# A change to a kernel

A Trainium2 kernel in raw Bass. Each change is traced through the code before it is run; then its result is given, and at the end why.

## The inputs

From the reference program:

~~~python
D_MODEL = 1024
BATCH = 1
SEQ = 1024
DEPTH = 2
DEC_BATCH = 1
DEC_SEQ = 256
PAST_LEN = 128
N_MIXERS = 2
N_CONV_LAYERS = (DEPTH + 1) // 2
N_ATTN_LAYERS = DEPTH // 2
CONV_WIDTH = 31
N_HEADS = 16
HEAD_DIM = D_MODEL // N_HEADS
N_KV_HEADS = 4
GROUP = N_HEADS // N_KV_HEADS
WINDOW = 128
BLOCK = 128
D_FF = 2752
FFN_CONV_WIDTH = 3
LN_EPS = 1e-5
NEG_BIG = -1e30
DEEPNORM_ALPHA = (2.0 * DEPTH) ** 0.25
DEEPNORM_BETA = (8.0 * DEPTH) ** -0.25
kernel_name = "hybrid_conformer_swa_convffn_encoder"
_drawn_inputs = setup_inputs
def setup_inputs(seed: int = 0) -> dict:
    key = jax.random.key(seed)
    ks = jax.random.split(key, 32)
    D, F, KVD = D_MODEL, D_FF, N_KV_HEADS * HEAD_DIM
    nA, nB = N_CONV_LAYERS, N_ATTN_LAYERS
    def nrm(k, shape, scale):
        return jax.random.normal(k, shape, jnp.float32) * scale
    def gain(k, shape):
        return 1.0 + nrm(k, shape, 0.02)
    beta = DEEPNORM_BETA
    w_k = nrm(ks[10], (nB, D, KVD), D ** -0.5)
    w_v = nrm(ks[11], (nB, D, KVD), D ** -0.5 * beta)
    return {
        "x_prompt": nrm(ks[0], (BATCH, SEQ, D), 1.0),
        "x_sample": nrm(ks[1], (DEC_BATCH, DEC_SEQ, D), 1.0),
        "conv_w_pw1": nrm(ks[2], (nA, D, 2 * D), D ** -0.5),
        "conv_b_pw1": nrm(ks[3], (nA, 2 * D), 0.02),
        "conv_w_dw": nrm(ks[4], (nA, CONV_WIDTH, D), CONV_WIDTH ** -0.5),
        "conv_b_dw": nrm(ks[5], (nA, D), 0.02),
        "conv_norm_g": gain(ks[6], (nA, D)),
        "conv_norm_b": nrm(ks[7], (nA, D), 0.02),
        "conv_w_pw2": nrm(ks[8], (nA, D, D), D ** -0.5 * beta),
        "conv_b_pw2": nrm(ks[9], (nA, D), 0.02),
        "attn_w_q": nrm(ks[12], (nB, D, N_HEADS * HEAD_DIM), D ** -0.5),
        "attn_w_kv": jnp.concatenate([w_k, w_v], axis=-1),
        "attn_w_o": nrm(ks[13], (nB, N_HEADS * HEAD_DIM, D), D ** -0.5 * beta),
        "attn_sink": nrm(ks[14], (nB, N_HEADS), 0.5),
        "ffn_w_up": nrm(ks[15], (DEPTH, D, 2 * F), D ** -0.5),
        "ffn_w_dw": nrm(ks[16], (DEPTH, FFN_CONV_WIDTH, 2 * F), FFN_CONV_WIDTH ** -0.5),
        "ffn_b_dw": nrm(ks[17], (DEPTH, 2 * F), 0.02),
        "ffn_w_down": nrm(ks[18], (DEPTH, F, D), F ** -0.5 * beta),
        "ln_mix_g": gain(ks[19], (DEPTH, D)),
        "ln_mix_b": nrm(ks[20], (DEPTH, D), 0.02),
        "ln_ffn_g": gain(ks[21], (DEPTH, D)),
        "ln_ffn_b": nrm(ks[22], (DEPTH, D), 0.02),
    }
def setup_inputs(seed=0):
    import zlib
    import numpy as np
    out = dict(_drawn_inputs(seed))
    spreads = {}
    factors = {'conv_b_pw1': 8.0,
     'conv_b_dw': 6.591,
     'conv_norm_g': 22.647,
     'conv_norm_b': 24.206,
     'conv_b_pw2': 21.607,
     'attn_sink': 8.0,
     'ffn_b_dw': 6.666}
    for name, (base, spread) in spreads.items():
        noise = np.random.default_rng([zlib.crc32(name.encode()), seed]).standard_normal(out[name].shape)
        drawn = base * np.exp(spread * noise) if base else spread * noise
        out[name] = __import__('jax').numpy.asarray(drawn.astype(out[name].dtype))
    for name, factor in factors.items():
        out[name] = (out[name] * factor).astype(out[name].dtype)
    return out
~~~

## The kernel

This version passes the check below. Parts that the changes do not touch are left out, as marked.

~~~python
from contextlib import ExitStack
import concourse.bass as bass
from concourse import mybir
F32 = mybir.dt.float32
F32R = mybir.dt.float32r
I32 = mybir.dt.int32
ALU = mybir.AluOpType
ACT = mybir.ActivationFunctionType
AX_X = mybir.AxisListType.X
P = 128
HALF = 512
RAW = 4
RING = 8
class Count:
# ... lines 15 to 23 left out
    def rounds(self, engine, count, body, per_round):
        body(0, True)
        before = self.n
# ... lines 27 to 31 left out
def trunk(nc, w, out_prompt, out_sample, residual_dram):
    D = w["x_prompt"].shape[2]
    S0, S1 = w["x_prompt"].shape[1], w["x_sample"].shape[1]
    T = S0 + S1
    TT = T // P
    KT = D // P
    T0 = S0 // P
# ... lines 39 to 56 left out
    CHUNKS = [(0, HALF), (HALF, HALF), (S0, S1)]
    assert S0 == 2 * HALF and S1 <= HALF and FR == 64 and D == 2 * HALF and HD == 64
# ... lines 59 to 63 left out
    assert 2 * PAIRS_F + 1 == FT and FT % 2 == 1
    H_STEPS = FT + 1
    H_RING = 4
    UNIT = 2
    B_PW1 = 0
# ... lines 69 to 75 stand in the diff
    N_FFN = N_UP + N_DOWN_PIECES
    RAWS_UP = 4 * FT + 2
# ... lines 78 to 85 left out
    FFN_BASE = [B_FFN0, B_FFN1]
    RAW_BASE = [B_FFN0, B_FFN1 - FEWER]
    N_RAWS = N_PIECES - 2 * FEWER
    with ExitStack() as ctx:
        def sb(name, shape, dt=F32, where=ctx):
            return where.enter_context(nc.sbuf_tensor(name, shape, dt))
# ... lines 92 to 105 left out
        with ExitStack() as a:
            gain_end = sb("gain_rows_end", [P, D], where=a)
            shift_end = sb("shift_rows_end", [P, D], where=a)
# ... lines 109 to 148 left out
        mv = sb("mean_var", [P, TT, 2])
# ... lines 150 to 207 left out
        turned = sem("tile_turned")
        turned_hi = sem("turned_hi")
        turned_lo = sem("turned_lo")
# ... lines 211 to 227 left out
        std_ready = sem("std_ready")
        conv_var = sem("conv_variances_ready")
        conv_std = sem("conv_deviations_ready")
        var_ready = sem("var_ready")
        gains_landed = sem("gains_landed")
        bias_landed = sem("bias_landed")
        ln_ready = sem("ln_ready")
        out_gained = sem("out_gained")
        inverse_ready = sem("inverse_ready")
        out_normed = sem("out_normed")
        out_ready = sem("out_ready")
# ... lines 239 to 273 left out
        down_kept = sem("ffn_down_kept")
# ... lines 275 to 300 left out
        DOWN = []
        for phase, name in enumerate(PHASES):
            m_all = range(PAIRS_F)
            h_of = {"p2": [("h", 2 * m + 1, 0) for m in m_all], "p1": [("h", 2 * m, 0) for m in m_all],
                    "p4": [("h", 2 * m + 1, HALF) for m in m_all], "p5": [("s", m, 0) for m in m_all],
                    "p6": [("s", m, 1) for m in m_all], "p7": [("s", m, 2) for m in m_all],
                    "p3": [("s", m, 3) for m in m_all], "e22": []}[name]
            w_of = {"p2": [("w", 2 * m + 1, 0) for m in m_all], "p1": [("w", 2 * m, 0) for m in m_all],
                    "p3": [("w", 2 * m + 1, 1) for m in m_all], "p5": [("t", m, 0) for m in m_all],
                    "p6": [("t", m, 1) for m in m_all], "p7": [("t", m, 2) for m in m_all],
                    "p4": [("t", m, 3) for m in m_all], "e22": []}[name]
            if name in ("p2", "p4", "e22", "p3"):
                t0, n = {"p2": (0, 0), "p4": (HALF, 0), "e22": (HALF, 1), "p3": (0, 1)}[name]
                h_of += [("h", f, t0) for f in (FT - 1, FT)]
                w_of += [("w", f, n) for f in (FT - 1, FT)]
# ... lines 316 to 332 stand in the diff
            return min(N_DOWN_PIECES, first_piece(i - 3) + 8) if i >= 4 else (3, 5, 6, 8)[i]
        def pieces_of(i):
            return range(pieces_by(i - 1) if i else 0, pieces_by(i))
# ... lines 336 to 357 left out
        for layer in range(DEPTH):
# ... lines 359 to 437 left out
        def _(sp):
# ... lines 439 to 488 left out
            def ffn_pieces(layer):
# ... lines 490 to 512 left out
                for i in range(H_ALL):
# ... lines 514 to 519 left out
                    if i >= H_RING:
                        sp.wait_ge(h_low, H_ALL * layer + i - H_RING + 1)
# ... lines 522 to 527 left out
                        sp.wait_ge(s_stored[v], 16 * PAIRS_F * (layer + 1))
                        source = s_dram[f, v]
# ... lines 530 to 537 stand in the diff
            def down_weight_sums(layer, f):
                down, done, t0 = w["ffn_w_down"][layer], 16 * PAIRS_F * layer, 4 * PAIRS_F * layer
# ... lines 540 to 555 left out
                else:
                    sp.wait_ge(tsum_ready, t0 + 4 * m + 3)
                    sp.dma_start(t_dram[m, 0], wst[0][:]).then_inc(w_stored[0], 16)
                    sp.dma_start(t_dram[m, 2], wst[1][:]).then_inc(w_stored[1], 16)
# ... lines 560 to 568 stand in the diff
                column_piece(raw_of(B_KV + j), w["attn_w_kv"][0], KVD, j, n=2, width=KVD)
            for j in range(4):
# ... lines 571 to 577 left out
            for n in range(2):
                for k in range(KT):
                    r = raw_of(B_O + n * KT + k)
                    slot_free(r)
                    for s in range(2):
                        sp.dma_start(raw[s * HD:(s + 1) * HD, r % RAW, :],
# ... lines 584 to 591 stand in the diff
        HALVES = (slice(0, HD), slice(HD, P))
        MOVED_FROM = (HALVES[1], HALVES[0])
        ROW = S0 + PAD + S1
        EARLY = 4
# ... lines 596 to 605 left out
        TILES_TO = [(c0 + n) // P for c0, n in CHUNKS]
        def last_diag(j):
            where = slice(None), j // TILES_TO[0], cols(j % TILES_TO[0])
# ... lines 609 to 611 left out
        assert (LAST_PAIRS - 1) // TILES_TO[0] < LAST_ROW
        last_glu = [part[:].rearrange("p k t -> p (k t)")[:, LAST_ROW * XW:LAST_ROW * XW + WIDE] for part in (XH, XL)]
        N_PROJ = 2 * TT
# ... lines 615 to 621 stand in the diff
            out = []
            for item in text.split(","):
                what, j = item.split()
                out.append((what, tuple(int(v) for v in j.split(".")) if "." in j else int(j)))
# ... lines 626 to 630 left out
        TAIL_ORDER_V = steps("add 0, add 1, add 2, stats 8, add 3, norm 8, stats 9, low 8, norm 9, low 9")
        @block.gpsimd
        def _(pool):
            step = Count()
            pool.memset(ident[:], 0.0).then_inc(pool_step, step.one())
            pool.wait_ge(pool_step, step.now())
            pool.affine_select(out=ident[:], in_=ident[:], compare_op=ALU.not_equal, fill=1.0, base=0,
                               pattern=[[-1, P]], channel_multiplier=1).then_inc(consts_ready, 1)
            pool.memset(eps[:, 0:1], EPS).then_inc(pool_step, step.one())
# ... lines 640 to 647 left out
            def split_low(p, hi_value):
                pool.wait_ge(piece_hi, hi_value)
                pool.tensor_tensor(WL[:, ring(p), :], raw[:, raw_of(p) % RAW, :], WH[:, ring(p), :].bitcast(F32),
                                   ALU.subtract).then_inc(piece_split, 1)
            pool.iota(dist_i[:], pattern=[[-1, 3 * P]], base=P, channel_multiplier=1).then_inc(pool_step, step.one())
            pool.wait_ge(pool_step, step.now())
            pool.tensor_copy(dist[:], dist_i[:]).then_inc(pool_step, step.one())
            pool.wait_ge(pool_step, step.now())
            pool.affine_select(out=dist[:], in_=dist[:], compare_op=ALU.is_ge, fill=FAR, base=0,
                               pattern=[[1, 3 * P]], channel_multiplier=-1).then_inc(pool_step, step.one())
            pool.wait_ge(pool_step, step.now())
# ... lines 659 to 675 left out
            def normalise_part(i, half):
                pool.wait_ge(recip_ready, 2 * i + half + 1)
                for s in range(by_vector(i, half).stop, (half + 1) * HALF_HEADS):
                    part = probs_of(i)[:, s, score_columns(ATT[i][0])]
                    ins = pool.tensor_scalar(part, part, srec[:, i % 4, s:s + 1], None, ALU.mult)
                ins.then_inc(probs_ready_pool, 1)
            def low(p, source):
                pool.wait_ge(piece_hi, p + 1)
                pool.tensor_tensor(WL[:, ring(p), :], source, WH[:, ring(p), :].bitcast(F32), ALU.subtract
# ... lines 685 to 687 left out
            def first_row_sum(layer, j):
                pool.wait_ge(res_stored[j], 16 * (RES_FFN + 2 * layer))
                pool.wait_ge(cell_turned, CELLS * layer + 2 * j + 2)
# ... lines 691 to 697 stand in the diff
                pool.wait_ge(halves_summed, 4 * layer + j + 1)
                pool.tensor_tensor(a11, a21, a11, ALU.subtract).then_inc(s2_ready, 1)
            def row_sum_3(layer, j):
                pool.wait_ge(cell_turned, CELLS * layer + 8 + j + 1)
                pool.wait_ge(s2_ready, 4 * layer + j + 1)
                pool.tensor_tensor(y[:, j, 0:HALF], y[:, j + 4, HALF:D], y[:, j, 0:HALF], ALU.subtract
                                   ).then_inc(s3_ready, 1)
            def row_sum_4(layer, j):
                pool.wait_ge(s1_ready, 4 * layer + j + 1)
                pool.wait_ge(halves_summed, 4 * layer + j + 1)
                pool.tensor_tensor(y[:, j, HALF:D], y[:, j, HALF:D], y[:, j + 4, 0:HALF], ALU.subtract
# ... lines 709 to 711 left out
            def s3(layer, m):
# ... lines 713 to 719 left out
                pool.tensor_tensor(s3_rows[:], a11, a21, ALU.subtract).then_inc(hsum_ready, 1)
            def s1(layer, m):
# ... lines 722 to 725 left out
                pool.tensor_tensor(a21, a21, a22, ALU.add).then_inc(hsum_ready, 1)
            def s2(layer, m):
                a11, a12, a21, a22 = h_halves(m)
                pool.wait_ge(hsum_ready, 4 * (PAIRS_F * layer + m) + 2)
                pool.tensor_tensor(a11, a21, a11, ALU.subtract).then_inc(hsum_ready, 1)
            def s4(layer, m):
# ... lines 732 to 734 left out
                pool.tensor_tensor(a12, a12, a11, ALU.subtract).then_inc(hsum_ready, 1)
            def t1(layer, m):
# ... lines 737 to 740 left out
                pool.tensor_tensor(b11, b12, b11, ALU.subtract).then_inc(tsum_ready, 1)
            def t3(layer, m):
# ... lines 743 to 746 left out
                pool.tensor_tensor(b12, b22, b12, ALU.subtract).then_inc(tsum_ready, 1)
            def t2(layer, m):
# ... lines 749 to 751 left out
                pool.tensor_tensor(b22, b22, b11, ALU.subtract).then_inc(tsum_ready, 1)
            def t4(layer, m):
# ... lines 754 to 757 left out
                pool.tensor_tensor(b21, b21, t2_rows, ALU.subtract).then_inc(tsum_ready, 1)
            def ffn(layer):
# ... lines 760 to 781 left out
                for f in range(1, FT + 1):
                    m = (f - 2) // 2
                    sums = {} if f == 1 else {1: s3, 3: t1, 5: t3, 6: t2} if f % 2 == 0 else {1: s1, 2: s2, 4: s4, 6: t4}
                    for j in range(ROLES):
                        if f < FT:
                            role_low(layer, f, j)
                        elif j < 3:
# ... lines 789 to 791 left out
                        if j in sums:
# ... lines 793 to 807 stand in the diff
            stretch(B_Q, B_O)
# ... lines 809 to 811 left out
            pool.wait_ge(probs_turned, 2 * KEYS_TO[LAST_UNITS])
# ... lines 813 to 820 stand in the diff
            def product(out, left, right, first, last, uses=0, more=False):
# ... lines 822 to 834 left out
                return WH[:, s, c], WL[:, s, c]
# ... lines 836 to 845 stand in the diff
                    for j in range(4):
                        mm = pe.transpose(bank[TURN_BANK[use][t] + half][:, cols(j)],
                                          y[:, t, cols(4 * half + j)], ident[:])
                    mm.then_inc(turned, 1)
            def turn_cell(layer, c):
                tile, half, _, _, _ = cell(c)
# ... lines 852 to 858 stand in the diff
                elif CELL_BANK[c] in (2, 3):
# ... lines 860 to 863 left out
            def turn_x(t):
                pe.wait_ge(x_landed[t], 16)
                turn_tile(0, t)
            pe.wait_ge(consts_ready, 2)
            for t in range(TILES_TO[0]):
                turn_x(t)
            def turn_tables():
                pe.wait_ge(consts_ready, 3)
                pe.wait_ge(tables_landed, 16 * N_TABLE_DMAS)
                pe.wait_ge(turned_lo, 2 * TILES_TO[1])
# ... lines 874 to 949 left out
            def pw1_round(i, first):
                for c in range(2):
                    for ch, (c0, n) in enumerate(CHUNKS):
                        s = 3 * c + ch
                        if first and c == 0:
                            pe.wait_ge(turned_lo, 2 * TILES_TO[ch])
# ... lines 956 to 984 left out
            for t in range(2, TT):
                if t in TILES_TO[:2]:
                    pe.wait_ge(conv_done, KT + 1 + TILES_TO.index(t))
# ... lines 988 to 991 left out
            def projection_bank(use, n, t):
                if n == 0:
                    if t >= 8:
                        pe.wait_ge(proj_kept, N_PROJ * use + t - 7)
                    return bank[t % 8]
                pe.wait_ge(proj_kept, N_PROJ * use + (t + 3 if t < 4 else TT + t - 3))
# ... lines 998 to 1006 left out
            def out_projection(base, use):
# ... lines 1008 to 1020 left out
                for t in range(TT - 2):
                    for k in range(KT):
                        project(base, use, 1, k, t)
                    if 2 <= t < 6:
                        if t == 2:
                            pe.wait_ge(proj_kept, N_PROJ * use + TT)
# ... lines 1027 to 1033 left out
            def ffn(layer):
# ... lines 1035 to 1049 left out
                def sections(f):
# ... lines 1051 to 1053 left out
                    kept, summed, first = kept0 + 4 * f, summed0 + 3 * f, f == 0
# ... lines 1055 to 1061 left out
                    def p1():
                        pe.wait_ge(piece_split, p + 2)
                        if f >= 2:
                            pe.wait_ge(up_kept, kept - 4)
# ... lines 1066 to 1075 left out
                    def p2():
# ... lines 1077 to 1084 left out
                    def p6():
                        pe.wait_ge(piece_split, p + 4)
                        pe.wait_ge(up_kept, kept + 1)
# ... lines 1088 to 1090 left out
                    def p7():
# ... lines 1092 to 1097 left out
                    def p5():
                        pe.wait_ge(piece_split, p + 6)
                        pe.wait_ge(up_kept, kept + 2)
# ... lines 1101 to 1103 left out
                    def p4():
                        pe.wait_ge(piece_split, p + 7)
                        pe.wait_ge(up_kept, kept + 3)
# ... lines 1107 to 1109 left out
                    def p3():
# ... lines 1111 to 1138 left out
                def down_bank_free(phase, j):
                    same = [q for q in range(phase) if PHASE_BANKS[q] == PHASE_BANKS[phase]]
                    if same:
                        pe.wait_ge(down_kept, N_DOWN * layer + 4 * same[-1] + j + 1)
# ... lines 1143 to 1164 left out
                def down_step(i):
                    phase, h_from, w_from, first, final = DOWN[i]
                    _, hi, lo = h_slot(i)
                    p = base + N_UP + i
                    pe.wait_ge(h_low, H_ALL * layer + i + 1)
                    pe.wait_ge(piece_split, p + 1)
                    weights = WH[:, ring(p), :], WL[:, ring(p), :]
                    for j in range(4):
                        out = bank[PHASE_BANKS[phase][j]][:]
                        if first:
                            down_bank_free(phase, j)
                        if w_from[:2] != ("w", FT):
                            mm = product(out, (hi[:, cols(j)], lo[:, cols(j)]), weights,
                                         first and not PHASE_GOES_ON[phase],
                                         final or h_from[:2] == ("h", FT - 1), uses=j == 3,
                                         more=PHASE_GOES_ON[phase])
# ... lines 1181 to 1184 left out
                    if not final:
# ... lines 1186 to 1192 stand in the diff
                    _, hi, lo = h_slot(i)
                    pe.wait_ge(h_low, H_ALL * layer + i + 1)
                    for n in range(2):
# ... lines 1196 to 1198 left out
                        for t in range(2):
                            out = bank[SMP_BANKS[2 * n + t]][:]
# ... lines 1201 to 1208 left out
                for f in range(FT):
# ... lines 1210 to 1219 stand in the diff
                        sample_step(i - N_BLOCK)
# ... lines 1221 to 1246 left out
            pe.wait_ge(down_kept, 4 * len(PHASES))
            for what, j in END_ORDER:
# ... lines 1249 to 1255 stand in the diff
                        v_projection(j)
# ... lines 1257 to 1324 left out
        def _(act):
# ... lines 1326 to 1332 left out
            def load_gains(ln, where=(gain[:], shift[:])):
                for rows, vec in zip(where, norm_vectors(ln)):
                    vec = vec.to_broadcast([P, D])
                    if len(rows.shape) == 3:
# ... lines 1337 to 1348 stand in the diff
            load_x(0, 2)
            act.wait_ge(raw_landed[1], 16)
            load_x(2, 4)
            x_high(0, 0)
            x_high(0, 1)
            act.wait_ge(raw_landed[3], 16)
            load_x(4, 7)
            x_high(0, 2)
            x_high(0, 3)
            load_x(7, TT)
            for t in range(4, TT):
                x_high(0, t)
# ... lines 1361 to 1435 left out
            def conv_deviation(t0, t1):
                act.wait_ge(conv_var, t1)
                act.activation(std[:, t0:t1], mv[:, t0:t1, 1], ACT.Sqrt, bias=eps[:, 0:1]).then_inc(conv_std, 1)
# ... lines 1439 to 1470 left out
            conv_deviation(EARLY, TT)
# ... lines 1472 to 1482 left out
            def ffn(layer):
                base, r0, mix, use = FFN_BASE[layer], RAW_BASE[layer], 2 * layer, 2 * layer + 1
                x0, y0, w0, s0 = UPS_X * layer, UPS_Y * layer, UPS_W * layer, UPS_S * layer
# ... lines 1486 to 1498 stand in the diff
                    for c in range(first, first + 4):
# ... lines 1500 to 1517 left out
                def h_part(i):
                    rows, n = h_shape(i)
                    landed_raw, hi, _ = h_slot(i)
                    act.wait_ge(h_landed[i % H_RING], 16 * (layer * len(range(i % H_RING, H_ALL, H_RING)) + i // H_RING + 1))
# ... lines 1522 to 1524 left out
                def next_high(f, j):
# ... lines 1526 to 1531 left out
                    elif j == 2:
# ... lines 1533 to 1541 left out
                def keep(out, source):
                    act.activation(out, source, ACT.Copy).then_inc(up_kept, 1)
# ... lines 1544 to 1550 stand in the diff
                    keep(gate[:, HALF:S0], bank[f % 2][:])
                def keep_p7(f):
# ... lines 1553 to 1690 left out
                silu(FT)
# ... lines 1692 to 1698 stand in the diff
                        for part in range(4):
# ... lines 1700 to 1705 left out
                        load_gains(use, GAIN_ROWS[use])
                    if tile_at(i - 1) is not None:
                        deviation(use, tile_at(i - 1))
# ... lines 1709 to 1724 stand in the diff
            def keep(out, n, scale=1.0):
# ... lines 1726 to 1729 left out
            for what, j in END_ORDER_S:
                if what == "dev":
                    deviation(1, j)
                elif what == "high":
                    x_high(1, j)
                    store_residual(j)
                elif what == "k":
# ... lines 1737 to 1793 left out
            last_tiles = range(8, TT)
# ... lines 1795 to 1802 stand in the diff
            def norm_stats(ln, t, written):
# ... lines 1804 to 1808 left out
                dve.bn_aggr(mv[:, t, :], stats[:, t % 2, :, :]).then_inc(var_ready, 1)
            def norm_apply(ln, t, between=lambda: None):
                second = ln % 2 == 0 and t >= T0
                gain_row, shift_row = (gain_end[:], shift_end[:]) if second else GAIN_ROWS[ln]
                tile = y[:, t, :]
# ... lines 1814 to 1824 stand in the diff
                                         op0=ALU.mult, op1=ALU.add).then_inc(ln_ready, 1)
# ... lines 1826 to 1832 stand in the diff
            for t in range(TT):
                x_low(0, t)
# ... lines 1835 to 1843 left out
            dve.tensor_tensor(ident_half[:], ident[:, HALVES[0]], ident[:, HALVES[1]], ALU.add).then_inc(tab_kept, 1)
# ... lines 1845 to 1861 left out
            dve.tensor_tensor(last_lo[:], last_tab[:], last_hi[:].bitcast(F32), ALU.subtract).then_inc(tab_kept, 1)
# ... lines 1863 to 1869 left out
            def conv_taps(c, i, between=lambda: None):
# ... lines 1871 to 1874 left out
                dve.tensor_tensor(parts[0][0], parts[0][0], moved[:, parts[0][1]], ALU.add).then_inc(vec_step, vs.one())
                dve.tensor_tensor(parts[1][0], parts[1][0], moved[:, parts[1][1]], ALU.add).then_inc(moved_added, 1)
# ... lines 1877 to 1899 left out
            def conv_round(i, first, last=False):
                for c in range(2):
                    if not first:
                        dve.wait_ge(conv_done, i * 2 + c - 1)
                    for ch, (c0, n) in enumerate(CHUNKS):
                        s = 3 * c + ch
                        dve.wait_ge(sig_ready, i * 6 + s + 1)
                        dve.scalar_tensor_tensor(
# ... lines 1908 to 1910 left out
                            op0=ALU.add, op1=ALU.mult).then_inc(glu_done, 1)
# ... lines 1912 to 1923 left out
            def conv_stats(t):
# ... lines 1925 to 1929 left out
                dve.bn_aggr(mv[:, t, :], stats[:, t % 2, :, :]).then_inc(conv_var, 1)
# ... lines 1931 to 1936 left out
            def silu_low(b, k):
                c0, n = CHUNKS[b]
                dve.wait_ge(silu_hi, KT * b + k + 1)
                dve.tensor_tensor(XL[:, k, c0:c0 + n], act_out[b][:, k, :], XH[:, k, c0:c0 + n].bitcast(F32),
                                  ALU.subtract).then_inc(silu_lo, 1)
            def conv_norm(t):
                dve.tensor_scalar(normed[:, t, :], normed[:, t, :], mv[:, t, 0:1], rstd[:, t:t + 1],
                                  ALU.subtract, ALU.mult).then_inc(cn_ready, 1)
# ... lines 1945 to 1961 left out
            def ffn(layer):
                use, mix, base, r0 = layer, 2 * layer, FFN_BASE[layer], RAW_BASE[layer]
# ... lines 1964 to 1966 left out
                def add(n, t):
                    m, half = n * TT + t, slice(n * HALF, (n + 1) * HALF)
                    dve.wait_ge(proj_done, N_PROJ * use + m + 1)
# ... lines 1970 to 1974 left out
                def cell_low(c):
                    _, _, into, k, at = cell(c)
                    dve.wait_ge(cell_hi, CELLS * layer + c + 1)
                    dve.tensor_tensor(into[1][:, k, at], bank[CELL_BANK[c]][:].rearrange("p (k t) -> p k t", t=P),
                                      into[0][:, k, at].bitcast(F32), ALU.subtract).then_inc(cell_lo, 1)
# ... lines 1980 to 1982 left out
                def weight_sums(f, between=lambda: None):
# ... lines 1984 to 1988 left out
                    dve.tensor_tensor(b11, b12, b11, ALU.subtract).then_inc(t_ready, 1)
                    dve.wait_ge(raw_landed[(r + 3) % RAW], landed(r + 3))
                    dve.wait_ge(t_ready, sums + 1)
                    dve.tensor_tensor(t2_sum[:], b22, b11, ALU.subtract).then_inc(t_ready, 1)
                    between()
                    dve.tensor_tensor(b12, b22, b12, ALU.subtract).then_inc(t_ready, 1)
# ... lines 1995 to 1997 left out
                    dve.tensor_tensor(b21, b21, t2_sum[:], ALU.subtract).then_inc(t_ready, 1)
                def rest_weight_sum():
# ... lines 2000 to 2003 left out
                    dve.tensor_tensor(b1, b2, b1, ALU.subtract).then_inc(t_ready, 1)
                def sum_bank(rows, b):
                    dve.tensor_tensor(rows, rows, b[:], ALU.add).then_inc(up_summed, 1)
# ... lines 2007 to 2046 left out
                def hidden(f):
# ... lines 2048 to 2052 left out
                    dve.scalar_tensor_tensor(out=up_out[f % 2][0:rows, :], in0=gate_out[0:rows, :], scalar=1.0 / ALPHA,
                                             in1=up_out[f % 2][0:rows, :], op0=ALU.mult, op1=ALU.mult).then_inc(ffn_prod, 1)
                def h_part(i):
                    rows, n = h_shape(i)
                    landed_raw, hi, lo = h_slot(i)
                    dve.wait_ge(h_high, H_ALL * layer + i + 1)
                    out = lo[:, 0:n] if rows == P else hi[FR:P, 0:n]
                    dve.tensor_tensor(out, landed_raw[0:rows, 0:n], hi[0:rows, 0:n].bitcast(F32), ALU.subtract
                                      ).then_inc(h_low, 1)
                def add_down(t, n, b, done):
# ... lines 2063 to 2065 left out
                    dve.tensor_tensor(y[:, t, half], y[:, t, half], bank[b][:], ALU.add).then_inc(down_kept, 1)
                def add_phase(phase):
                    t0, n = PHASE_SUMS[phase]
                    for j in range(4):
                        add_down(t0 + j, n, PHASE_BANKS[phase][j], 4 * phase + j + 1)
# ... lines 2071 to 2086 stand in the diff
                    if use == 0:
                        dve.wait_ge(bias_landed, 16)
                        dve.scalar_tensor_tensor(out=y[:, t, :], in0=y[:, t, :], scalar=ALPHA,
                                                 in1=pw2_bias[:], op0=ALU.mult, op1=ALU.add
                                                 ).then_inc(vec_step, vs.one())
                        dve.wait_ge(vec_step, vs.now())
                    add(0, t)
                    if use == 0 and t == 3:
                        for k in range(KT):
                            silu_low(2, k)
                for t in range(T0):
                    add_and_stats(t)
                    norm_apply(mix, t, (lambda: (cell_low(2 * t - 2), cell_low(2 * t - 1))) if 1 <= t <= 4 else lambda: None)
# ... lines 2100 to 2141 left out
                h_part(3)
# ... lines 2143 to 2163 stand in the diff
                            add_sample(j)
                        elif what == "stats":
                            down_stats(j)
                        elif what == "norm":
                            norm_apply(1, j)
                        else:
                            x_low(1, j)
                else:
# ... lines 2172 to 2174 left out
                    out_gain(8)
                    add_sample(3)
                    down_stats(9)
                    out_inverse(8)
# ... lines 2179 to 2213 left out
            def heads_low(i):
# ... lines 2215 to 2217 left out
                dve.tensor_tensor(XL[where], bank[AV_BANKS[i % 2]][:].rearrange("p (k t) -> p k t", t=P),
                                  XH[where].bitcast(F32), ALU.subtract).then_inc(av_lo, 1)
# ... lines 2220 to 2227 left out
            dve.tensor_scalar(sink_neg[:], sink[:], -1.0, None, ALU.mult).then_inc(vec_step, vs.one())
# ... lines 2229 to 2277 left out
~~~

## The check

Each version is built for the chip and then run in the instruction-level simulator with its race detector on. The run must end, and the outputs must be finite and agree with the reference within bounds. A version can fail by a data race, a semaphore race, a deadlock, NaN or inf, wrong values, a read of memory that it has not written, or a refusal by the build. The simulator fills memory that was never written with NaN and refuses most reads of bytes that still belong to an earlier tile.

## Change 1, to the kernel above

~~~diff
--- before.py
+++ after.py
@@ -69,7 +69,8 @@
     B_PW2 = B_PW1 + 2 * KT * UNIT
     B_FFN0 = B_PW2 + 2 * KT
     N_UP = ROLES * FT + 3
-    PHASES = ("p2", "p7", "p1", "p4", "p6", "e22", "p5", "p3")
+    PHASES = ("p2", "e22", "p1", "p6", "p5", "p3", "p7", "p4")
+    A_PHASES = ("p2", "p1", "p6", "p5", "p3")
     N_BLOCK = 7 * PAIRS_F + 8
     H_ALL = N_BLOCK + H_STEPS
     N_DOWN_PIECES = N_BLOCK + 2 * H_STEPS
@@ -316,17 +317,18 @@
             for q, (h_from, w_from) in enumerate(zip(h_of, w_of)):
                 DOWN.append((phase, h_from, w_from, q == 0, q == len(h_of) - 1))
         assert len(DOWN) == N_BLOCK
-        A_BANKS, B_BANKS, SMP_BANKS = (4, 3, 2, 0), (7, 5, 1, 6), (5, 1, 4, 0)
-        PHASE_BANKS = [A_BANKS if name in ("p2", "p1", "p6", "p5", "p3") else B_BANKS for name in PHASES]
+        A_BANKS, B_BANKS, SMP_BANKS = (4, 3, 2, 0), (7, 5, 1, 6), (4, 0, 5, 1)
+        PHASE_BANKS = [A_BANKS if name in A_PHASES else B_BANKS for name in PHASES]
         PHASE_GOES_ON = [name in ("p4", "p6", "p5", "p3") for name in PHASES]
         PHASE_SUMS = [{"p2": (0, 0), "p1": (0, 0), "p7": (4, 1), "p4": (4, 0), "p6": (4, 0), "e22": (4, 1),
                        "p5": (4, 1), "p3": (0, 1)}[name] for name in PHASES]
         PHASE_END = [max(i for i in range(N_BLOCK) if DOWN[i][0] == phase) for phase in range(len(PHASES))]
         N_DOWN = 4 * len(PHASES) + 4
-        LN_ORDER = [4, 5, 6, 7, 0, 1, 2, 3, 8, 9]
-        LN_STEP = [69, 72, 75, 78, 82, 85, 88, 91]
-        def position(ln, t):
-            return LN_ORDER.index(t) if ln % 2 else t
+        END_A, END_B = PHASE_END[PHASES.index("p3")], PHASE_END[PHASES.index("p4")]
+        LN_STEP = [END_A + 3 + 5 * t for t in range(4)] + [END_B + 2 + 4 * t for t in range(4)]
+        LN_BESIDE = len(LN_STEP)
+        LN_FROM = {0: 0, 2: TT + TT - LN_BESIDE}
+        assert LN_STEP[-1] + 8 < H_ALL
         def first_piece(i):
             return min(i, N_BLOCK) + 2 * max(i - N_BLOCK, 0)
         def pieces_by(i):
@@ -530,8 +532,8 @@
                     sp.dma_start(h_slot(i)[0][0:rows, 0:n], source).then_inc(h_landed[i % H_RING], 16)
                     if i == H_RING - 1:
                         store_last_weight_sum(layer, PAIRS_F)
-                    if layer == 1 and i - 7 in LN_STEP:
-                        store_out(LN_STEP.index(i - 7))
+                    if layer == 1 and i - 9 in LN_STEP:
+                        store_out(LN_STEP.index(i - 9))
             def store_last_weight_sum(layer, m):
                 sp.wait_ge(tsum_ready, 4 * PAIRS_F * layer + 4 * m)
                 sp.dma_start(t_dram[m - 1, 3], wst[0][:]).then_inc(w_stored[0], 16)
@@ -560,9 +562,8 @@
                     sp.dma_start(t_dram[m, 1], wst[2][:]).then_inc(w_stored[2], 16)
                     sp.wait_ge(w_stored[0], 2 * done + 32 * m + 16)
                     sp.dma_start(wst[0][:], down[odd, 0:HALF]).then_inc(w_landed[0], 16)
-            def store_out(place):
-                t = LN_ORDER[place]
-                sp.wait_ge(out_ready, place + 1)
+            def store_out(t):
+                sp.wait_ge(out_ready, LN_BESIDE + t + 1)
                 sp.dma_start(out_rows[t], y[:, t, :]).then_inc(out_stored, 16)
             ffn_pieces(0)
             for j in range(4):
@@ -584,8 +585,9 @@
                                      o_rows[k // GROUP, s, k % GROUP, :, n * HALF:(n + 1) * HALF]
                                      ).then_inc(raw_landed[r % RAW], 16)
             ffn_pieces(1)
-            for place in (8, 9):
-                store_out(place)
+            for t in range(TT):
+                if t >= LN_BESIDE or LN_STEP[t] + 9 >= H_ALL:
+                    store_out(t)
             sp.wait_ge(out_stored, 16 * TT)
         N_TABLE_DMAS = 8 * DEPTH + 6
         V_TAPS = TAPS - 2 * TAP_PAIRS
@@ -615,7 +617,7 @@
         GAINS_BY = [32, 96, 128, 192]
         GAIN_ROWS = [(gain[:], shift[:]), [rows[:, :, T - P:T] for rows in rows_mid], (gain[:], shift[:]),
                      (gain_end[:], shift_end[:])]
-        TURN_BANK = [[4, 6, 4, 6, 4, 6, 4, 6, 4, 4], [6] * TT]
+        TURN_BANK = [[4, 6, 4, 6, 4, 6, 4, 6, 4, 4], [2] * 4 + [6] * (TT - 4)]
         GLU_COL = [PAD, PAD + HALF, PAD + S0 + PAD]
         BLOCKS = [(0, 4), (4, 8), (8, TT)]
         def steps(text):
@@ -691,7 +693,7 @@
                 pool.tensor_tensor(y[:, j, HALF:D], y[:, j, HALF:D], y[:, j, 0:HALF], ALU.add).then_inc(halves_summed, 1)
             def row_sums_12(layer, j):
                 a11, a21, a22 = y[:, j, 0:HALF], y[:, j + 4, 0:HALF], y[:, j + 4, HALF:D]
-                pool.wait_ge(ln_ready, TT * 2 * layer + j + 5)
+                pool.wait_ge(ln_ready, LN_FROM[2 * layer] + j + 5)
                 pool.wait_ge(res_stored[j + 4], 16 * (RES_FFN + 2 * layer))
                 pool.tensor_tensor(a21, a21, a22, ALU.add).then_inc(s1_ready, 1)
                 pool.wait_ge(s1_ready, 4 * layer + j + 1)
@@ -793,15 +795,15 @@
                             sums[j](layer, m if f % 2 == 0 else m)
                 for d in range(5, N_DOWN_PIECES):
                     down_low(d)
-                    if layer == 1:
-                        for place, step in enumerate(LN_STEP):
-                            if d == pieces_by(step + 4) - 1:
-                                add_shift(place)
-            def add_shift(place):
-                t = LN_ORDER[place]
-                pool.wait_ge(gains_landed, GAINS_BY[3])
-                pool.wait_ge(out_normed, place + 1)
-                pool.tensor_tensor(y[:, t, :], y[:, t, :], shift_end[:], ALU.add).then_inc(out_ready, 1)
+                    for t, step in enumerate(LN_STEP):
+                        if d == pieces_by(step + 4) - 1:
+                            add_shift(layer, t)
+            def add_shift(layer, t):
+                use = 2 * layer + 1
+                tile = y[:, t, :] if layer else y[:, t, :].rearrange("p (k t) -> p k t", t=P)
+                pool.wait_ge(gains_landed, GAINS_BY[use])
+                pool.wait_ge(out_normed, LN_BESIDE * layer + t + 1)
+                pool.tensor_tensor(tile, tile, GAIN_ROWS[use][1], ALU.add).then_inc(out_ready, 1)
             stretch(RING, B_FFN0)
             ffn(0)
             stretch(B_KV, B_Q)
@@ -813,8 +815,8 @@
             pool.wait_ge(av_done, KEYS_TO[LAST_UNITS])
             stretch(B_O, B_FFN1)
             ffn(1)
-            for place in (8, 9):
-                add_shift(place)
+            for t in (8, 9):
+                add_shift(1, t)
         @block.tensor
         def _(pe):
             owed = [False]
@@ -836,10 +838,11 @@
             def xpart(k, c0, n):
                 return XH[:, k, c0:c0 + n], XL[:, k, c0:c0 + n]
             def turn_tile(use, t):
-                place = position(use, t)
-                before = [s for s in range(place) if TURN_BANK[use][s] == TURN_BANK[use][t]]
-                if use > 0:
-                    pe.wait_ge(ln_ready, TT + place + 1)
+                before = [s for s in range(t) if TURN_BANK[use][s] == TURN_BANK[use][t]]
+                if use > 0 and t < LN_BESIDE:
+                    pe.wait_ge(out_ready, t + 1)
+                elif use > 0:
+                    pe.wait_ge(ln_ready, TT + t - LN_BESIDE + 1)
                 for half in range(2):
                     if before:
                         pe.wait_ge(turned_lo, 2 * (TT * use + before[-1]) + half + 1)
@@ -852,7 +855,7 @@
                 if 8 <= c < 24:
                     pe.wait_ge((s2_ready, s3_ready, s1_ready, s4_ready)[c // 4 - 2], 4 * layer + c % 4 + 1)
                 else:
-                    pe.wait_ge(ln_ready, TT * 2 * layer + tile + 1)
+                    pe.wait_ge(ln_ready, LN_FROM[2 * layer] + tile + 1)
                 before = [b for b in range(c) if CELL_BANK[b] == CELL_BANK[c]]
                 if before:
                     pe.wait_ge(cell_lo, CELLS * layer + before[-1] + 1)
@@ -1186,7 +1189,7 @@
                         mm.then_inc(h_used, 1)
                 def sample_bank_free(u):
                     b = SMP_BANKS[u]
-                    phase = len(PHASES) - 1 if b in A_BANKS else PHASES.index("e22")
+                    phase = PHASES.index("p3" if b in A_BANKS else "p4")
                     pe.wait_ge(down_kept, N_DOWN * layer + 4 * phase + PHASE_BANKS[phase].index(b) + 1)
                 def sample_step(f):
                     i = N_BLOCK + f
@@ -1210,10 +1213,11 @@
                     sections(f)
                 rest()
                 for i in range(H_ALL):
-                    if layer == 0 and i - 1 in LN_STEP:
-                        if i - 1 == LN_STEP[0]:
-                            pe.wait_ge(down_kept, 4 * (PHASES.index("e22") + 1))
-                        turn_tile(1, LN_ORDER[LN_STEP.index(i - 1)])
+                    if layer == 0 and i - 3 in LN_STEP:
+                        t = LN_STEP.index(i - 3)
+                        if t % 4 == 0:
+                            pe.wait_ge(down_kept, 4 * (PHASES.index("p4" if t else "p3") + 1))
+                        turn_tile(1, t)
                     if i < N_BLOCK:
                         down_step(i)
                     else:
@@ -1249,7 +1253,7 @@
                 if what == "turn":
                     turn_tile(1, j)
                 else:
-                    pe.wait_ge(turned_lo, 2 * (TT + ((8, 8, TT)[j[1]] if what == "k" else position(1, j) + 1)))
+                    pe.wait_ge(turned_lo, 2 * (TT + (TILES_TO[j[1]] if what == "k" else j + 1)))
                     if what == "k":
                         channel_projection(B_KV + 4 + 2 * j[0], j[1])
                     else:
@@ -1337,12 +1341,12 @@
                         vec = vec.rearrange("p (k t) -> p k t", t=P)
                     act.dma_start(rows, vec).then_inc(gains_landed, 16)
             def deviation(ln, t):
-                act.wait_ge(var_ready, TT * ln + position(ln, t) + 1)
+                act.wait_ge(var_ready, TT * ln + t + 1)
                 act.activation(std[:, t:t + 1], mv[:, t, 1:2], ACT.Sqrt, bias=eps[:, 1 if ln else 0:][:, 0:1]
                                ).then_inc(std_ready, 1)
             def x_high(use, t):
                 for half in range(2):
-                    act.wait_ge(turned, 2 * (TT * use + position(use, t)) + half + 1)
+                    act.wait_ge(turned, 2 * (TT * use + t) + half + 1)
                     act.activation(XH[:, 4 * half:4 * half + 4, cols(t)],
                                    bank[TURN_BANK[use][t] + half][:].rearrange("p (k t) -> p k t", t=P), ACT.Copy
                                    ).then_inc(turned_hi, 1)
@@ -1486,13 +1490,13 @@
                 tiles0 = (FT + 1) * layer
                 stored = RES_FFN + 2 * layer
                 def keep_residual(t):
-                    act.wait_ge(ln_ready, TT * mix + t + 1)
+                    act.wait_ge(ln_ready, LN_FROM[mix] + t + 1)
                     store_residual(t)
                 def cell_high(c):
                     _, _, into, k, at = cell(c)
                     act.wait_ge(cell_turned, CELLS * layer + c + 1)
                     if c == 24:
-                        act.wait_ge(ln_ready, TT * (mix + 1))
+                        act.wait_ge(ln_ready, LN_FROM[mix] + TT)
                     act.activation(into[0][:, k, at], bank[CELL_BANK[c]][:].rearrange("p (k t) -> p k t", t=P),
                                    ACT.Copy).then_inc(cell_hi, 1)
                 def cells_high(first):
@@ -1544,7 +1548,7 @@
                 def keep_p1(f):
                     act.wait_ge(ffn_x, x0 + 4 * f + 1)
                     if f == 0:
-                        act.wait_ge(ln_ready, TT * mix + T0)
+                        act.wait_ge(ln_ready, LN_FROM[mix] + T0)
                     keep(gate[:, 0:HALF], bank[f % 2][:])
                 def keep_u2(f):
                     act.wait_ge(ffn_x, x0 + 4 * f + 2)
@@ -1692,7 +1696,7 @@
                 store_h(FT)
                 for i in range(H_RING, H_ALL):
                     def tile_at(step):
-                        return LN_ORDER[LN_STEP.index(step)] if step in LN_STEP else None
+                        return LN_STEP.index(step) if step in LN_STEP else None
                     if i == 2 * H_RING:
                         act.wait_ge(*h_kept(layer, FT - 1))
                         act.wait_ge(*h_kept(layer, FT))
@@ -1709,16 +1713,16 @@
                     for d in pieces_of(i):
                         down_high(d)
                     h_part(i)
-                    if layer == 0 and tile_at(i - 5) is not None:
-                        x_high(1, tile_at(i - 5))
-                        store_residual(tile_at(i - 5))
-                    if layer == 1 and tile_at(i - 2) is not None:
-                        scale_out(tile_at(i - 2))
+                    if tile_at(i - 2) is not None:
+                        scale_out(layer, tile_at(i - 2))
+                    if layer == 0 and tile_at(i - 7) is not None:
+                        x_high(1, tile_at(i - 7))
+                        store_residual(tile_at(i - 7))
             def store_residual(t):
                 act.dma_start(residual_rows[t], y[:, t, :]).then_inc(res_stored[t], 16)
-            def scale_out(t):
-                act.wait_ge(out_gained, position(3, t) + 1)
-                act.wait_ge(inverse_ready, position(3, t) + 1)
+            def scale_out(layer, t):
+                act.wait_ge(out_gained, LN_BESIDE * layer + t + 1)
+                act.wait_ge(inverse_ready, LN_BESIDE * layer + t + 1)
                 act.activation(y[:, t, :], y[:, t, :], ACT.Copy, scale=rstd[:, t:t + 1]).then_inc(out_normed, 1)
             ffn(0)
             unit = 0
@@ -1795,8 +1799,8 @@
             for t in last_tiles:
                 deviation(3, t)
                 if t - 1 in last_tiles:
-                    scale_out(t - 1)
-            scale_out(TT - 1)
+                    scale_out(1, t - 1)
+            scale_out(1, TT - 1)
         @block.vector
         def _(dve):
             vs = Count()
@@ -1814,11 +1818,11 @@
                 if ln == 1:
                     tile = tile.rearrange("p (k t) -> p k t", t=P)
                 dve.wait_ge(gains_landed, GAINS_BY[ln] + (32 if second else 0))
-                dve.wait_ge(var_ready, TT * ln + position(ln, t) + 1)
+                dve.wait_ge(var_ready, TT * ln + t + 1)
                 dve.scalar_tensor_tensor(out=tile, in0=tile, scalar=mv[:, t, 0:1], in1=gain_row,
                                          op0=ALU.subtract, op1=ALU.mult).then_inc(vec_step, vs.one())
                 between()
-                dve.wait_ge(std_ready, TT * ln + position(ln, t) + 1)
+                dve.wait_ge(std_ready, TT * ln + t + 1)
                 dve.reciprocal(rstd[:, t:t + 1], std[:, t:t + 1]).then_inc(vec_step, vs.one())
                 dve.wait_ge(vec_step, vs.now())
                 dve.scalar_tensor_tensor(out=tile, in0=tile, scalar=rstd[:, t:t + 1], in1=shift_row,
@@ -1826,7 +1830,7 @@
             def x_low(use, t):
                 for half in range(2):
                     k = slice(4 * half, 4 * half + 4)
-                    dve.wait_ge(turned_hi, 2 * (TT * use + position(use, t)) + half + 1)
+                    dve.wait_ge(turned_hi, 2 * (TT * use + t) + half + 1)
                     dve.tensor_tensor(XL[:, k, cols(t)],
                                       bank[TURN_BANK[use][t] + half][:].rearrange("p (k t) -> p k t", t=P),
                                       XH[:, k, cols(t)].bitcast(F32), ALU.subtract).then_inc(turned_lo, 1)
@@ -2071,16 +2075,17 @@
                 def add_sample(u):
                     add_down(8 + u % 2, u // 2, SMP_BANKS[u], 4 * len(PHASES) + u + 1)
                 def down_stats(t):
-                    kept = 4 * len(PHASES) + t - 5 if t >= 8 else 4 * PHASES.index("p5" if t >= 4 else "p3") + t % 4 + 1
+                    kept = 4 * len(PHASES) + t - 5 if t >= 8 else 4 * PHASES.index("p4" if t >= 4 else "p3") + t % 4 + 1
                     norm_stats(mix + 1, t, (down_kept, N_DOWN * layer + kept))
                 def out_gain(t):
-                    dve.wait_ge(gains_landed, GAINS_BY[3])
-                    dve.wait_ge(var_ready, TT * 3 + position(3, t) + 1)
-                    dve.scalar_tensor_tensor(out=y[:, t, :], in0=y[:, t, :], scalar=mv[:, t, 0:1],
-                                             in1=gain_end[:], op0=ALU.subtract, op1=ALU.mult
+                    tile = y[:, t, :] if layer else y[:, t, :].rearrange("p (k t) -> p k t", t=P)
+                    dve.wait_ge(gains_landed, GAINS_BY[mix + 1])
+                    dve.wait_ge(var_ready, TT * (mix + 1) + t + 1)
+                    dve.scalar_tensor_tensor(out=tile, in0=tile, scalar=mv[:, t, 0:1],
+                                             in1=GAIN_ROWS[mix + 1][0], op0=ALU.subtract, op1=ALU.mult
                                              ).then_inc(out_gained, 1)
                 def out_inverse(t):
-                    dve.wait_ge(std_ready, TT * 3 + position(3, t) + 1)
+                    dve.wait_ge(std_ready, TT * (mix + 1) + t + 1)
                     dve.reciprocal(rstd[:, t:t + 1], std[:, t:t + 1]).then_inc(inverse_ready, 1)
                 for t in range(TT):
                     dve.wait_ge(res_landed[t], 16 * (2 * use + 1))
@@ -2143,21 +2148,17 @@
                 hidden(FT)
                 for i in range(H_RING, H_ALL):
                     def tile_at(step):
-                        return LN_ORDER[LN_STEP.index(step)] if step in LN_STEP else None
+                        return LN_STEP.index(step) if step in LN_STEP else None
                     h_part(i)
                     if i - 2 in PHASE_END:
                         add_phase(PHASE_END.index(i - 2))
                     if tile_at(i) is not None:
                         down_stats(tile_at(i))
-                        if layer == 1:
-                            out_gain(tile_at(i))
+                        out_gain(tile_at(i))
                     if tile_at(i - 1) is not None:
-                        if layer == 0:
-                            norm_apply(1, tile_at(i - 1))
-                        else:
-                            out_inverse(tile_at(i - 1))
-                    if layer == 0 and tile_at(i - 6) is not None:
-                        x_low(1, tile_at(i - 6))
+                        out_inverse(tile_at(i - 1))
+                    if layer == 0 and tile_at(i - 8) is not None:
+                        x_low(1, tile_at(i - 8))
                 if layer == 0:
                     for what, j in TAIL_ORDER_V:
                         if what == "add":
~~~

### Trace

1. Hunks in order.
   - `PHASES` is reordered and `A_PHASES` is new.
   - `SMP_BANKS` becomes (4,0,5,1). `LN_STEP`, `LN_BESIDE` and `LN_FROM` replace `LN_ORDER` and `position`.
   - SP: `store_out(t)` waits on `out_ready` from 8 upward, at offset 9, with a tail loop.
   - `TURN_BANK[1]` uses banks 2/3 for tiles 0-3 and 6/7 for the rest.
   - Pool: `row_sums_12` gets a new `ln_ready` base; `add_shift(layer, t)` now runs in both layers.
   - PE: `turn_tile`, `turn_cell`, `sample_bank_free`, the turn at `i - 3`, and the `turned_lo` wait for K/V.
   - ACT: `deviation`, `x_high`, the `ln_ready` bases, `scale_out(layer, t)` in both layers, `x_high` at `i - 7`.
   - DVE: `norm_apply`, `x_low`, `down_stats`, `out_gain`, `out_inverse`; layer 0 takes the split norm for tiles 0-7.

2. Sizes. 2752 rows make 21 tiles of 128 and one of 64, so FT = 21 and PAIRS_F = 10. Then H_STEPS = 22, N_BLOCK = 78, H_ALL = 100, N_DOWN_PIECES = 122. Phases with edges have 12 steps, e22 has 2 and the others 10.
   - New ranges: p2 0-11, e22 12-13, p1 14-23, p6 24-33, p5 34-43, p3 44-55, p7 56-65, p4 66-77.
   - END_A = 55 and END_B = 77, so `LN_STEP` = 58, 63, 68, 73, 79, 83, 87, 91. The assert gives 91 + 8 = 99 < 100 and holds.

3. Does the order keep the algebra? Banks A run p2, p1, p6, p5, p3, the same sequence as before. Banks B run e22, p7, p4 instead of p7, p4, e22. p4 goes on from p7, directly before it in B. e22 and p7 are not in `PHASE_GOES_ON`, so each begins a fresh group. By the Trainium skill's PSUM page a `first_mm` clears bits over the bank's written quadrants, so p7 discards e22. That is harmless only if e22 was kept: `down_bank_free` for p7 takes `same[-1]` = e22 and waits for its `down_kept`. The sums go to the same `PHASE_SUMS` cells, so the totals agree.

4. Is each tile complete when its statistics are taken? Tiles 0-3 receive p2, p1 and p3; p3 is index 5, and `down_stats` waits 20 + t + 1. Tiles 4-7 receive e22, p6, p5, p7, p4; p4 is index 7 and the wait is 28 + t%4 + 1. No phase after p3 adds to tiles 0-3, so normalising them at 58 does not meet a later add.

5. e22 now adds into `y[4..7]` at DVE step 15, where the first add to those tiles used to be p7's at step 23. Is the residual back by then? The deciding lines in `add_down` and before the loop are left out; no fault can be rested on them. The operands `h` FT-1 and FT were already fetched at steps 10 and 11 by p2.

6. Phase hand-over, for deadlock. PE step 24 waits for p1's adds, done by DVE at i = 25 after `h_part(25)`. That part reuses the ring place of step 21; the pieces ACT handles at i = 25 end at first_piece(22)+8-1 = 29, whose ring place held piece 21. PE has passed both. The same distances hold at 14, 34 and 44; at 66, p4 waits for p7's adds at DVE 67, which needs only place 63 and piece 63.

7. Turn of tile 0. DVE 57 adds p3; DVE 58 runs stats and gain; ACT 59 deviation; DVE 59 inverse; ACT 60 `scale_out`. Pool adds the shift after d = `pieces_by(62) - 1` = 66. PE turns at i = 61. Can PE at 61 be waiting on something that needs PE 61? Piece 66 is handled by ACT at i = 62 before `h_part(62)`; its ring place held piece 58, already used by PE. `h_part(61)` reuses place 57. No cycle.

8. Turn of tile 1 at PE 66 waits `turned_lo` 2*10 + half + 1, given by DVE at 58 + 8 = 66 after `h_part(66)`, which needs place 62. Its `out_ready` 2 comes at d = 71, ACT 67, place of piece 63. Both are behind PE.

9. Sample region. Tile 4: stats at DVE 79 after p4's adds in the same iteration; d = `pieces_by(83) - 1` = 89, whose place held piece 81, used by sample step i = 79; PE turns at 82. Tile 5 at PE 86 waits for DVE 87; ACT 87 handles pieces 96 and 97, places of 88 and 89, used at i = 83. Tile 7: d = 113, PE 94, `x_high` at 98, `x_low` at 99, inside the loop. The cycle does not form.

10. PSUM conflicts. Tiles 0-3 use banks 2/3 after `down_kept` 24, so p3's reads are over; p7 and p4 use 7, 5, 1, 6. Tiles 4-7 use 6/7 after `down_kept` 32; samples use 4, 0, 5, 1. `sample_bank_free`: bank 4 waits 20+1, bank 0 waits 20+4, bank 5 waits 28+2, bank 1 waits 28+3, matching positions in `A_BANKS` and `B_BANKS`. Within banks 2/3 and 6/7 the `before` list waits for `turned_lo` of the previous tile. Disjoint throughout. The banks of the closing K/V projections are left out.

11. Semaphore totals.
   - `ln_ready`: ln 0 gives 10; ln 1 now only tiles 8 and 9, giving 12; ln 2 starts at 12 = `LN_FROM[2]`. Turn of 8 and 9 waits 11 and 12. Cell 24 in layer 1 waits 22, all of ln 2.
   - `out_gained`, `inverse_ready`, `out_normed` and `out_ready` each give 8 in layer 0, then 9-18; tail waits for tiles 8 and 9 are 17 and 18.
   - `var_ready` and `std_ready` still get ten per norm, now in tile order.
   One engine increments each, so no other increment can meet a wait.

12. `gains_landed` is a shared DMA semaphore, and the DMA page warns that two DMAs in flight can fill each other's count. Pool newly waits 96. Before that `scale_out` required `out_gained`, which required DVE's own wait at 96, and Pool then waits on `out_normed`; the rows had been observed before Pool reads them. When ACT issues the ln 2 load is left out.

13. New operands. Layer 0 rearranges `y` to (k t), and `GAIN_ROWS[1]` is `rows[:, :, T-P:T]`, matching [P, 8, 128]. Pool touches only SBUF here. If those columns belong to a buffer that `x_high(1, 9)` rewrites, that comes after turn 9, which follows turn 7 and so Pool's `out_ready` 8. Closed through PE.

14. Residual stores: ACT stores `y[t]` after `x_high(1, t)`, which waits for `turned`, which PE issued after `out_ready`. Pool's write is therefore ordered before the DMA. `rstd` and `std` are per-tile columns, and `scale_out` waits on `inverse_ready`.

15. Output stores, layer 1: SP at i = step + 9; for tile 7, 100 is outside the loop and the tail condition `LN_STEP[t] + 9 >= H_ALL` catches it with 8 and 9. All ten are stored once. Tile 0's store at i = 67 follows d = 66, whose piece landed earlier.

16. K/V: chunk 0 waits 2*(10+4) and chunk 1 waits 2*18; tiles are now turned in numeric order, so each chunk is covered.

17. Weighing: no printed line yields a fault. The riskiest new access is the transpose of tiles 0-3 into banks 2/3 in the middle of p7 and p4; `pe.wait_ge(down_kept, 4 * (PHASES.index("p4" if t else "p3") + 1))` closes it. The remaining risk lies in omitted lines, mainly e22's earlier add and other `ln_ready` users. The forecast is a pass.

Verdict before the run: it passes the check (chance of passing: 80 in 100).

### Result

The version passed the check. It also gave the right result on a Trainium2 chip.

## Why change 1 passed

A near version deadlocked:

~~~text
DeadlockException: Deadlock detected!
simulate(): machine quiescent with 33 timeline(s) still parked — deadlock:
  core 0 I-1083: parked on SemWait { wait: SyncWait { sync_type: semaphore, id: 105, ant_name: Some("piece_split"), wait_mode: sem_ge_imm, wait_value: Some(313), wait_reg: None }, receive_overhead_ns: 0 }
  core 0 I-11556: parked on SemWait { wait: SyncWait { sync_type: semaphore, id: 151, ant_name: Some("ln_ready"), wait_mode: sem_ge_imm, wait_value: Some(11), wait_reg: None }, receive_overhead_ns: 29 }
[cut]
~~~

From that version to this one (the hunks that bear on the fault; 4 others are left out):

~~~diff
--- before.py
+++ after.py
@@ -327,6 +327,6 @@
         END_A, END_B = PHASE_END[PHASES.index("p3")], PHASE_END[PHASES.index("p4")]
         LN_STEP = [END_A + 3 + 5 * t for t in range(4)] + [END_B + 2 + 4 * t for t in range(4)]
-        EARLY = len(LN_STEP)
-        LN_FROM = {0: 0, 2: TT + TT - EARLY}
+        LN_BESIDE = len(LN_STEP)
+        LN_FROM = {0: 0, 2: TT + TT - LN_BESIDE}
         assert LN_STEP[-1] + 8 < H_ALL
         def first_piece(i):
@@ -840,8 +840,8 @@
             def turn_tile(use, t):
                 before = [s for s in range(t) if TURN_BANK[use][s] == TURN_BANK[use][t]]
-                if use > 0 and t < EARLY:
+                if use > 0 and t < LN_BESIDE:
                     pe.wait_ge(out_ready, t + 1)
                 elif use > 0:
-                    pe.wait_ge(ln_ready, TT + t - EARLY + 1)
+                    pe.wait_ge(ln_ready, TT + t - LN_BESIDE + 1)
                 for half in range(2):
                     if before:
~~~

The most fragile place is the hand-over of tiles 0-7 to the transposes in layer 0. Those tiles no longer increment `ln_ready`; they finish through Pool's `add_shift` and `out_ready`. `turn_tile` keeps this right with `if use > 0 and t < LN_BESIDE`, where `LN_BESIDE = len(LN_STEP)` is 8, so all eight tiles wait for `out_ready`.

The near version called the constant `EARLY`. The same function later assigns `EARLY = 4`, for uses such as `conv_deviation(EARLY, TT)`. `LN_FROM` was computed at once with 8, but nested functions called later read 4. Tile 4 then took the `ln_ready` branch with TT + 4 - 4 + 1 = 11. That is the parked value in the message; tile 8 would have waited for 15, so the instruction is very likely PE's turn of tile 4.

After the ten increments of norm 0, the eleventh comes only from tile 8's norm. That norm needs the sample sums, which PE finishes only after this turn at step 82: a cycle. The rule comes from the code: a nested function reads the enclosing variable's value when called. The distinct name removes it. The parked `piece_split` wait likely follows from the same stall.

The trace in hindsight. The forecast was right. Steps 7 to 11 decided it: their piece, ring and `ln_ready` counts recount correctly with 8. No step asked whether the new names were used elsewhere, so the collision was never tested.
Step 5 is false in "were already fetched at steps 10 and 11 by p2": `p2` takes `("h", f, 0)`, while `e22` takes `("h", f, HALF)` at its own steps 12 and 13.
Step 6 is false in "The same distances hold at 14": PE 14 waits for p2, which ends at 11 and is added at DVE 13, one step before rather than one after.
Steps 5, 10 and 12 name left-out lines; step 13 guesses which buffer holds the gain rows. The pass settles the residual's return for these simulated and chip runs.

To carry over. When a change adds a constant that nested functions read, search the whole enclosing function for another assignment of that name, and compute each wait with the value held when the nested function is called.
